# Two-layer modulated transformer with RWKV, latent attention, gated recurrence and feed-forward

A Trainium2 kernel in Tile, and a series of changes to it. Each change is traced through the code, then its result is given.

The kernel keeps the transposed activations as eight [128, 512] tiles `xT` and streams weights through the small pools `WR`, `WH` and `WL`, splitting each into a high and a low part so that three matmuls approximate one fp32 product. Layer 0 projects a normalised, modulated input, prepares four head pairs, writes masked chunk matrices into `A_all` and carries a state through eight chunks before the latent attention part; layer 1 has its own mixer, and feed-forward blocks use `ffn`. Matmuls accumulate in PSUM tiles, the vector and scalar engines evacuate and transform them, the GpSimd engine clears buffers, and DMAs bring inputs in. Every tile belongs to a tagged pool with a fixed number of slots, and the waits for the data follow from the recorded reads and writes of the tiles in code order.

## The inputs

The reference program's inputs, by name, type and shape:

~~~text
x: float32 [1, 512, 1024]
c: float32 [1, 1024]
positions: int32 [1, 512]
ada_w: float32 [2, 1024, 6144]
ada_b: float32 [2, 6144]
norm_mix: float32 [2, 1024]
norm_ffn: float32 [2, 1024]
w_in_even: float32 [1, 1024, 2464]
mla_q_norm: float32 [1, 384]
mla_w_uq: float32 [1, 384, 768]
mla_kv_norm: float32 [1, 256]
mla_w_ukv: float32 [1, 256, 1024]
rwkv_mu: float32 [1, 1792]
rwkv_w0: float32 [1, 512]
rwkv_w2: float32 [1, 64, 512]
rwkv_a0: float32 [1, 512]
rwkv_a2: float32 [1, 64, 512]
rwkv_g2: float32 [1, 128, 512]
rwkv_k_k: float32 [1, 512]
rwkv_k_a: float32 [1, 512]
rwkv_r_k: float32 [1, 8, 64]
rwkv_ln_w: float32 [1, 512]
rwkv_ln_b: float32 [1, 512]
w_out_even: float32 [1, 1024, 1024]
w_in_odd: float32 [1, 1024, 4096]
hg_lb_logits: float32 [2, 1024]
hg_out_norm: float32 [1, 128]
w_out_odd: float32 [1, 1024, 1024]
ffn_w_gate: float32 [2, 1024, 2816]
ffn_w_up: float32 [2, 1024, 2816]
ffn_w_down: float32 [2, 2816, 1024]
final_norm: float32 [1024]
~~~

## The kernel

This version passes the check below. Parts that the changes do not touch are left out, as marked.

~~~python
from contextlib import ExitStack
from itertools import cycle
import numpy as np
import concourse.bass as bass
import concourse.tile as tile
from concourse import mybir
F32 = mybir.dt.float32
F32R = mybir.dt.float32r
I32 = mybir.dt.int32
NX = 2
MJ, MK = 2, 1
HEAD_OUT = (1, 2, 2, 3)
ADA_A = [1, 2, 1, 0]
ADA_H = [1, 3, 2, 2, 5, 2, 1, 4]
BF16 = mybir.dt.bfloat16
U8 = mybir.dt.uint8
AF = mybir.ActivationFunctionType
ALU = mybir.AluOpType
AX = mybir.AxisListType
PSUM = bass.MemoryType.PSUM
P = 128
T = 512
D = 1024
KT = 8
NB = 4
HID = 2816
HT = 22
C_DEC = float(np.exp(-0.5))
EPS = 1e-6
SCALE = 96.0 ** -0.5
NEG = -1.0e30
TWO_PI = 6.283185307179586
PI2_A = 6.28125
MAGIC = 12582912.0
def _cut(v, bits):
    m, e = np.frexp(v)
    return float(np.ldexp(np.floor(m * 2.0 ** bits), e - bits))
PI2_B = _cut(TWO_PI - PI2_A, 11)
PI2_C = float(np.float32(TWO_PI - PI2_A - PI2_B))
INV_FREQ = np.array([
# ... lines 41 to 45 left out
    def __init__(self):
        self.at, self.n = {}, 0
    def add(self, name, n):
        self.at[name] = (self.n, n)
        self.n += n
PRM = Cols()
# ... lines 52 to 55 left out
CST = Cols()
for _n, _k in (("ident", 128), ("cent", 128), ("BB", 128), ("B2", 2)):
    CST.add(_n, _k)
MSK = Cols()
for _n, _k in (("rw", 256), ("hg", 80), ("diag", 32)):
    MSK.add(_n, _k)
def _const_arrays():
    c = np.zeros((P, CST.n), np.float32)
    m = np.zeros((P, MSK.n), np.float32)
    i = np.arange(P)
    def put(a, cols, name, v):
        o, n = cols.at[name]
        a[:, o:o + n] = v
# ... lines 69 to 87 left out
def _build(tc, I, out, dbg=None):
    nc = tc.nc
    with ExitStack() as ctx:
        _body(ctx, tc, nc, I, out, dbg or {})
def _body(ctx, tc, nc, I, out, dbg):
    V, S_, G, TE = nc.vector, nc.scalar, nc.gpsimd, nc.tensor
    cnt = [0]
    def nm(s):
        cnt[0] += 1
        return f"{s}_{cnt[0]}"
    def pools(stack, *specs, space=None):
        def make(bufs, n=T, dt=F32):
            tag = nm("p")
            kw = {"space": space} if space else {}
            pool = stack.enter_context(tc.tile_pool(name=tag, bufs=bufs, **kw))
            return lambda d=None: pool.tile([P, n], d or dt, tag=tag, name=nm("t"))
        return [make(*sp) if isinstance(sp, tuple) else make(sp) for sp in specs]
    cp = ctx.enter_context(tc.tile_pool(name="cp", bufs=1))
    WR, WH, WL = pools(ctx, (2, 1024), (2, 1024, F32R), (2, 1024, F32R))
    tp = ctx.enter_context(tc.tile_pool(name="tp", bufs=8))
    X_, = pools(ctx, 8)
    TB = {1: 4, 2: 4, 4: 8, 8: 6}
    def t_(n, dt=F32, own=""):
        return tp.tile([P, n], dt, tag=f"t{n}{own}", name=nm("t"), bufs=4 if own else TB[n])
    def dump(name, ap):
        if name in dbg:
            nc.sync.dma_start(out=dbg[name], in_=ap)
    def load(pool, name, n, dt=F32):
        t = pool.tile([P, n], dt, name="c_" + name)
        nc.sync.dma_start(out=t, in_=I[name])
        return t
    cond = cp.tile([P, D], F32, name="cond")
    nc.sync.dma_start(out=cond[0:1], in_=I["c"])
    condT = cp.tile([P, KT], F32, name="condT")
    nc.scalar.dma_start(out=condT, in_=I["cT"])
    cst = cp.tile([P, CST.n], F32, name="cst")
    nc.scalar.dma_start(out=cst[:, :P], in_=I["cst"][:, :P])
    xT = [X_() for _ in range(KT)]
    prm = cp.tile([P, PRM.n], F32, name="prm")
    ones, means = cp.tile([P, 1], F32, name="ones"), cp.tile([P, 2], F32, name="means")
    V.memset(ones, 1.0)
    V.memset(means[:, 0:1], 1.0 / 256)
    V.memset(means[:, 1:2], 1.0 / 384)
    msk = cp.tile([P, MSK.n], U8, name="msk")
    def pr(name, j=0, n=1):
        o, _ = PRM.at[name]
        return prm[:, o + j:o + j + n]
    def cs_(name):
        o, n = CST.at[name]
        return cst[:, o:o + n]
    def mk(name, j=0, n=None):
        o, w = MSK.at[name]
        return msk[:, o + j:o + j + (n or w)]
    ident = cs_("ident")
    blk = lambda b: slice(b * P, (b + 1) * P)
    c4 = lambda t: t.rearrange("p (c t) -> p c t", c=4)
    c8 = lambda t: t.rearrange("p (c t) -> p c t", c=8)
    def split(raw, hi, lo, n=T):
        S_.copy(hi[:, :n], raw[:, :n])
        V.tensor_tensor(out=lo[:, :n], in0=raw[:, :n], in1=hi[:, :n].bitcast(F32), op=ALU.subtract)
    wsets, wnext = [(WR, WH, WL)], [0]
    def wload(ap, n, keep=False):
        wnext[0] += 1
        R, H, L = wsets[wnext[0] % len(wsets)]
        raw = R()
        nc.sync.dma_start(out=raw[:, :n], in_=ap)
        hi, lo = H(), L()
        split(raw, hi, lo, n)
        return (hi, lo, raw) if keep else (hi, lo)
    def mm3(ps, w, offs, xs, first=True, last=True):
        n = len(offs)
        hi, lo = w
        for q, o in enumerate(offs):
            xh, xl = xs[q]
            a, b = hi[:, o:o + P], lo[:, o:o + P]
            TE.matmul(ps, a, xh, start=first and q == 0, stop=False)
            TE.matmul(ps, b, xh, start=False, stop=False)
            TE.matmul(ps, a, xl, start=False, stop=last and q == n - 1)
    OFF = [k * P for k in range(KT)]
    early = []
    def dense(PA, ap, xs):
        w = early.pop(0) if early else wload(ap, len(xs) * P)
        ps = PA()
        mm3(ps, w, OFF[:len(xs)], xs)
        return ps
    def rsqrt(src, n, mul, add, cap=None, own=""):
        v = t_(n, own=own)
        V.tensor_scalar(out=v, in0=src, scalar1=mul, scalar2=add, op0=ALU.mult, op1=ALU.add)
        y = t_(n, I32, own)
        V.tensor_scalar(out=y, in0=v.bitcast(I32), scalar1=-0.5, scalar2=float(0x5F3759DF), op0=ALU.mult, op1=ALU.add)
        y = y.bitcast(F32)
        a = t_(n, own=own)
        V.scalar_tensor_tensor(out=a, in0=y, scalar=-0.5, in1=y, op0=ALU.mult, op1=ALU.mult)
        V.tensor_tensor(out=a, in0=a, in1=v, op=ALU.mult)
        z = t_(n, own=own)
        V.scalar_tensor_tensor(out=z, in0=a, scalar=1.5, in1=y, op0=ALU.add, op1=ALU.mult)
        V.tensor_tensor(out=a, in0=z, in1=z, op=ALU.mult)
        V.tensor_tensor(out=a, in0=a, in1=v, op=ALU.mult)
        V.scalar_tensor_tensor(out=v, in0=a, scalar=-10.0 / 3.0, in1=a, op0=ALU.add, op1=ALU.mult)
        V.tensor_scalar(out=v, in0=v, scalar1=0.375, scalar2=1.875, op0=ALU.mult, op1=ALU.add)
        y = t_(n, own=own)
        V.tensor_tensor(out=y, in0=z, in1=v, op=ALU.mult)
        if cap is not None:
            V.tensor_single_scalar(out=y, in_=y, scalar=cap, op=ALU.min)
        return y
    def transpose4(ps, src):
        for b in range(NB):
            TE.transpose(ps[:, blk(b)], src[:, blk(b)], ident)
    class Stats:
        def __init__(self, n, alloc):
            self.n, self.alloc, self.acc, self.last = n, alloc, None, None
        def close(self):
            V.tensor_tensor(out=self.acc, in0=self.acc, in1=self.last, op=ALU.add)
            self.last = None
        def add(self, x):
            if self.acc is None:
                self.acc = self.last
            elif self.last is not None:
                V.tensor_tensor(out=self.acc, in0=self.acc, in1=self.last, op=ALU.add)
            self.last = self.alloc()
            S_.activation(self.last, x, AF.Square)
        def end(self, PB):
            ps = PB()
            ts = [t for t in (self.acc, self.last) if t is not None]
            for t in ts:
                for b in range(NB):
                    TE.matmul(ps[:, b:b + 1], t[:, blk(b)], ones, start=t is ts[0] and b == 0,
                              stop=t is ts[-1] and b == NB - 1)
            return rsqrt(ps[:, :NB], NB, 1.0 / self.n, EPS)
    def token_bc(y, PB):
        ps = PB()
        for b in range(NB):
            TE.matmul(ps[:, blk(b)], y[:, b:b + 1].to_broadcast([P, P]), ident, start=b == 0, stop=b == NB - 1)
        return ps
    S_.activation(cond[0:1], cond[0:1], AF.Silu)
    S_.activation(condT, condT, AF.Silu)
    half_b = cp.tile([P, 96], F32, name="half_b")
    mods = [cp.tile([P, 48], F32, name=f"mod{l}") for l in range(2)]
    gA = [[cp.tile([P, KT], F32, name=f"gA{l}{s}") for s in range(2)] for l in range(2)]
    def ada(l, j, alloc):
        a = t_(2, own="a")
        n, q = 0, 0
        while n < D:
            w = alloc()
            m = w.shape[1]
            nc.sync.dma_start(out=w, in_=I[f"ada{l}"][j, :, n:n + m])
            V.scalar_tensor_tensor(out=w, in0=w, scalar=1.0, in1=cond[:, n:n + m],
                                   op0=ALU.mult, op1=ALU.mult, accum_out=a[:, q:q + 1])
            n, q = n + m, q + 1
        i = 48 * l + j
        if q == 1:
            scales(l, j, a[:, 0:1], bias=pr("ada_b", i))
        else:
            scales(l, j, a, bias=half_b[:, i:i + 1], accum_out=mods[l][:, j:j + 1])
    def ada_pe(l, j, ap, w, ps):
        nc.sync.dma_start(out=w, in_=ap)
        for k in range(KT):
            TE.matmul(ps, w[:, blk(k)], condT[:, k:k + 1], start=k == 0, stop=k == KT - 1)
        scales(l, j, ps, bias=pr("ada_b", 48 * l + j))
    def scales(l, j, src, **kw):
        mod = mods[l][:, j:j + 1]
        S_.activation(mod if "accum_out" not in kw else src, src, AF.Identity, **kw)
        for s, name, o in ((0, "norm_mix", 8), (1, "norm_ffn", 32)):
            if o <= j < o + 8:
                g = pr(name, 8 * l + j - o)
                S_.activation(gA[l][s][:, j - o:j - o + 1], mod, AF.Identity, scale=g, bias=g)
    def mod_tile(l, s, k, rb, M_, H_):
        sh = 24 * s + k
        u = M_()
        V.scalar_tensor_tensor(out=u, in0=xT[k], scalar=gA[l][s][:, k:k + 1], in1=rb, op0=ALU.mult, op1=ALU.mult)
        b = mods[l][:, sh:sh + 1]
        hi, lo = H_(), H_()
        S_.activation(hi, u, AF.Identity, bias=b)
        V.scalar_tensor_tensor(out=lo, in0=u, scalar=b, in1=hi.bitcast(F32), op0=ALU.add, op1=ALU.subtract)
        return hi, lo
    def norm_h(l, s, y, M_, H_, PB):
        rb = token_bc(y, PB)
        return [mod_tile(l, s, k, rb, M_, H_) for k in range(KT)]
    def residual(ps, k, gate, stats):
        V.scalar_tensor_tensor(out=xT[k], in0=ps, scalar=gate, in1=xT[k], op0=ALU.mult, op1=ALU.add)
        if stats:
            stats.add(xT[k])
    def ahead(l, s, ap, nxt, xg, ps, bp, rb):
        hi, lo, raw = wload(ap, D, keep=True)
        for k in range(KT):
# ... lines 273 to 278 left out
        early.extend(wload(n, D) for n in nxt)
        def end():
            w = WR()
            t, rbs = w[:, :T], w[:, T:]
            S_.copy(rbs, rb)
            V.tensor_tensor(out=t, in0=ps, in1=rbs, op=ALU.mult)
            return t, b, rbs
        return end
    def scaled(l, s, k, alloc):
        g = gA[l][s][:, k:k + 1]
        hi, lo = alloc(), alloc()
        S_.activation(hi, xT[k], AF.Copy, scale=g)
        V.scalar_tensor_tensor(out=lo, in0=xT[k], scalar=g, in1=hi.bitcast(F32), op0=ALU.mult, op1=ALU.subtract)
        return hi, lo
    def ffn(l, rb, first, extra=(), nxt=None):
        with ExitStack() as st:
            M_, A_, AD = pools(st, 8, (22, T, F32R), (2, 1024))
            PA = lambda: next(banks)()
            todo = list(extra)
            due = [0.0]
            def more(n):
                due[0] += n
                while todo and due[0] >= 1:
                    due[0] -= 1
                    ada(*todo.pop(0), AD)
# ... lines 304 to 308 left out
            for half in range(2):
                acts = []
                for j in range(half * nh, half * nh + nh):
                    sg = M_()
                    if j == 0:
                        S_.activation(sg, first[0], AF.Silu, bias=first[1])
                    else:
                        S_.activation(sg, dense(PA, I[f"fg{l}"][j], hs), AF.Silu)
                    V.tensor_tensor(out=sg, in0=dense(PA, I[f"fu{l}"][j], hs), in1=sg, op=ALU.mult)
# ... lines 318 to 320 left out
                    more(MJ)
                for k in range(KT):
                    ps = PA()
                    o = half * nh * P
                    mm3(ps, wload(I[f"fd{l}"][k, :, o:o + 6 * P], 6 * P), OFF[:6], acts[:6], last=False)
                    mm3(ps, wload(I[f"fd{l}"][k, :, o + 6 * P:o + nh * P], 5 * P), OFF[:5], acts[6:], first=False)
                    residual(ps, k, mods[l][:, 40 + k:41 + k], half and stats)
                    if half and nxt is not None:
                        xg.append(scaled(l + 1, 0, k, H_))
                    more(MK)
            rb = token_bc(stats.end(PB), PB)
            return rb, ahead(l + 1, 0, nxt[0], nxt[1:], xg, PA(), PB(), rb) if nxt is not None else None
    later = iter(range(16, 40))
    def gates(n, alloc):
        for _ in range(n):
            ada(0, next(later), alloc)
    with ExitStack() as l0:
        AB, RP, M_ = pools(l0, (1, 8 * 1024), 21, 20)
        HR = lambda: M_(F32R)
        lp = l0.enter_context(tc.tile_pool(name="lp", bufs=1))
        yh = [None] * KT
        pairs = [None] * 4
        e_all = lp.tile([P, 32], F32, name="e_all")
        bv = [lp.tile([P, T], F32, name=f"bv{p}") for p in range(4)]
        causal = lp.tile([P, T], BF16, name="causal")
        trig = lp.tile([P, T], F32, name="trig")
        n = NB * 16
        w = M_()
        pos, freq = trig[:, :NB].bitcast(I32), w[:, 2 * n:2 * n + 16]
        nc.scalar.dma_start(out=pos, in_=I["pos"])
        nc.scalar.dma_start(out=freq, in_=I["freq"])
        for k in range(KT):
            nc.sync.dma_start(out=xT[k], in_=I["xT"][k])
            if k == 3:
                nc.sync.dma_start(out=prm, in_=I["prm"])
                V.tensor_single_scalar(out=half_b, in_=pr("ada_b", 0, 96), scalar=0.5, op=ALU.mult)
        onesr = M_()[0:1, :P]
        V.memset(onesr, 1.0)
        with ExitStack() as st:
            PC, = pools(st, 2, space=PSUM)
            for q in range(2):
                ps, cq = PC(), cond[:, q * T:(q + 1) * T]
                TE.matmul(ps, onesr, cq[0:1], start=True, stop=True)
                (V.tensor_copy if q else S_.copy)(cq, ps)
            posf = t_(4)
            V.tensor_copy(posf, pos)
            ang, turns = w[:, :n], w[:, n:2 * n]
            V.tensor_tensor(out=ang.rearrange("p (b f) -> p b f", b=NB), in0=posf.unsqueeze(2).to_broadcast([P, NB, 16]),
                            in1=freq.unsqueeze(1).to_broadcast([P, NB, 16]), op=ALU.mult)
            def reduce(turn, consts):
                V.tensor_scalar(out=turns, in0=ang, scalar1=1.0 / turn, scalar2=MAGIC, op0=ALU.mult, op1=ALU.add)
                V.tensor_scalar(out=turns, in0=turns, scalar1=-MAGIC, scalar2=None, op0=ALU.add)
                for c in consts:
                    V.scalar_tensor_tensor(out=ang, in0=turns, scalar=-c, in1=ang, op0=ALU.mult, op1=ALU.add)
            reduce(TWO_PI * 4096.0, [c * 4096.0 for c in (PI2_A, PI2_B, PI2_C)])
            reduce(TWO_PI, (PI2_A, PI2_B, PI2_C))
            small = ang.rearrange("p (b f) -> p b f", b=NB)
            ang, turns = trig[:, :4 * n], trig[:, 4 * n:]
            big = ang.rearrange("p (b s f) -> p b s f", b=NB, s=4)
            V.tensor_scalar(out=big[:, :, 0:2], in0=small.unsqueeze(2).to_broadcast([P, NB, 2, 16]),
                            scalar1=float(np.float32(np.pi / 2)), scalar2=None, op0=ALU.add)
            V.tensor_scalar(out=big[:, :, 2], in0=small, scalar1=-1.0, scalar2=None, op0=ALU.mult)
            V.tensor_copy(big[:, :, 3], small)
            reduce(TWO_PI, (TWO_PI,))
            V.tensor_scalar(out=ang, in0=ang, scalar1=3.1415925, scalar2=-3.1415925, op0=ALU.min, op1=ALU.max)
        A_all = AB()
        A5 = A_all.rearrange("p (e g w q f) -> p e g w q f", e=2, g=4, w=2, q=4)
        A4 = [A5[:, :, c // 2, c % 2] for c in range(8)]
        chunk = lambda t, c: t[c // 4][:, (c // 2 % 2) * 256 + (c % 2) * P:(c // 2 % 2) * 256 + (c % 2) * P + P]
        SCA, = pools(l0, (1, 1024))
        with ExitStack() as ph:
            RT, = pools(ph, 9)
            pp = ph.enter_context(tc.tile_pool(name="pp", bufs=1))
            omu = pp.tile([P, 14], F32, name="omu")
            V.tensor_scalar(out=omu, in0=pr("mu", 0, 14), scalar1=-1.0, scalar2=1.0, op0=ALU.mult, op1=ALU.add)
            oka = pp.tile([P, 4], F32, name="oka")
            V.tensor_scalar(out=oka, in0=pr("k_a", 0, 4), scalar1=-1.0, scalar2=1.0, op0=ALU.mult, op1=ALU.add)
            rst = pp.tile([P, T], F32, name="rst")
            G.memset(rst, 1.0)
            G.memset(c8(rst)[:, :, 0:1], 0.0)
            def shifted(j, ps, alloc):
                o = alloc()
                S_.activation(o, ps, AF.Copy, scale=omu[:, j:j + 1])
                V.scalar_tensor_tensor(out=o[:, 1:], in0=ps[:, :T - 1], scalar=pr("mu", j), in1=o[:, 1:],
                                       op0=ALU.mult, op1=ALU.add)
                return o
            hs = []
            with ExitStack() as st:
                PA, PP = pools(st, 6, 2, space=PSUM)
                ss, cols = PP(), PP()
                for k in range(KT):
                    sq = M_()
                    S_.activation(sq, xT[k], AF.Square)
                    for b in range(NB):
                        TE.matmul(ss[:, b:b + 1], sq[:, blk(b)], ones, start=k == 0 and b == 0,
                                  stop=k == KT - 1 and b == NB - 1)
                first = lambda j, i: ada_pe(0, j, I["ada0p"][i], A_all[:, 1024 * i:1024 * i + 1024], cols[:, i:i + 1])
                first(8, 0)
                w = wload(I["win0a"][0], 768)
                first(0, 1)
                rb = token_bc(rsqrt(ss[:, :NB], NB, 1.0 / D, EPS), PP)
                ps6 = [PA() for _ in range(6)]
                for k in range(KT):
                    if k == 1:
                        first(9, 2)
                        first(1, 3)
                    elif k:
                        ada(0, 8 + k, RP)
                        ada(0, k, RP)
                    hs.append(mod_tile(0, 0, k, rb, M_, HR))
                    w = w if k == 0 else wload(I["win0a"][k], 768)
                    for j in range(6):
                        mm3(ps6[j], w, [j * P], [hs[k]], first=k == 0, last=k == KT - 1)
                pre = {j: shifted(j, ps6[j], RT if j == 0 else RP if j in (1, 4) else X_) for j in (5, 4, 0, 2, 3, 1)}
            G.memset(A_all, 0.0)
            PS, PT, PO = pools(l0, 2, 1, 1, space=PSUM)
            PP, PA1, PA2 = pools(ph, 1, 1, 2, space=PSUM)
            banks = cycle((PA2, PA2, PA1))
            PA = lambda: next(banks)()
            nc.sync.dma_start(out=cst[:, P:], in_=I["cst"][:, P:])
            g2 = load(lp, "g2", T)
            w = RT()
            nc.sync.dma_start(out=w, in_=I["causal"])
            V.tensor_copy(causal, w)
            w2a2 = load(pp, "w2a2", T)
            for o in range(0, MSK.n, T):
                n = min(T, MSK.n - o)
                w = RT()
                nc.sync.dma_start(out=w[:, :n], in_=I["msk"][:, o:o + n])
                V.tensor_copy(msk[:, o:o + n], w[:, :n])
            def rw_prep(p, d, wa):
                k, r, v = d["k"], d["r"], d["v"]
                zw = PT()
                TE.matmul(zw, w2a2[0:64, blk(p)], wa[0:64], start=True, stop=True)
                sw = RT()
                S_.activation(sw, zw, AF.Sigmoid, bias=pr("w0", p))
                za = PO()
                TE.matmul(za, w2a2[64:128, blk(p)], wa[64:128], start=True, stop=True)
                a = RT()
                S_.activation(a, za, AF.Sigmoid, bias=pr("a0", p))
                cs = RT()
                S_.activation(cs, k, AF.Square, scale=pr("k_k", p))
                ss = PP()
                for b in range(NB):
                    TE.matmul(ss[:, 2 * b:2 * b + 2], cs[:, blk(b)], cs_("B2"), start=b == 0, stop=b == NB - 1)
                ri = rsqrt(ss[:, :8], 8, 1.0, 0.0, cap=1e12)
                V.tensor_copy(c8(cs), ri.unsqueeze(2).to_broadcast([P, 8, 64]))
                yield
                rb = PP()
                transpose4(rb, cs)
                kk = RT()
                V.scalar_tensor_tensor(out=kk, in0=k, scalar=pr("k_k", p), in1=rb, op0=ALU.mult, op1=ALU.mult)
                pi = RT()
                V.tensor_tensor_scan(pi, rst, sw, 0.0, ALU.mult, ALU.add)
                mid = t_(8)
                V.tensor_copy(mid.unsqueeze(2), c8(pi)[:, :, 31:32])
                V.tensor_tensor(out=c8(pi), in0=c8(pi), in1=mid.unsqueeze(2).to_broadcast([P, 8, 64]),
                                op=ALU.subtract)
                pw = sw
                S_.activation(pw, pi, AF.Exp, scale=-C_DEC)
                S_.activation(pi, pi, AF.Exp, scale=C_DEC)
                pm, pn = t_(8), t_(8)
                S_.activation(pm, mid, AF.Exp, scale=C_DEC)
                S_.activation(pn, mid, AF.Exp, scale=-C_DEC)
                V.tensor_tensor(out=e_all[:, 8 * p:8 * p + 7].unsqueeze(2), in0=c8(pw)[:, 0:7, 63:64],
                                in1=pn[:, 1:8].unsqueeze(2), op=ALU.mult)
                k2 = cs
                S_.activation(k2, a, AF.Identity, scale=pr("k_a", p), bias=oka[:, p:p + 1])
                V.tensor_tensor(out=k2, in0=k2, in1=k, op=ALU.mult)
                rk = k
                V.scalar_tensor_tensor(out=rk, in0=r, scalar=pr("r_k", p), in1=k2, op0=ALU.mult, op1=ALU.mult)
                yield
                bp = PP()
                TE.matmul(bp, cs_("BB"), rk, start=True, stop=True)
                V.tensor_tensor(out=bv[p], in0=bp, in1=v, op=ALU.mult)
                S_.activation(bv[p], bv[p], AF.Identity, bias=pr("ln_b", p))
                ar, bk = [RP(), RP()], [RP(), RP()]
                g2v = lambda t, q: t[:, 256 * q:256 * q + 256].rearrange("p (g t) -> p g t", g=2)
                g4v = lambda t, q: t[:, 256 * q:256 * q + 256].rearrange("p (g w t) -> p g w t", g=2, w=2)
                inner = lambda t: t.rearrange("p (g x) -> p g x", g=2)[:, :, 64:192]
                inner4 = lambda t: t.rearrange("p (g w t) -> p g w t", g=2, w=4)[:, :, 1:3, :]
                outer = lambda t: t.rearrange("p (g w t) -> p g w t", g=2, w=4)[:, :, 0:4:3, :]
                for q in range(2):
                    V.tensor_tensor(out=inner(ar[q])[:, :, 1:], in0=g2v(kk, q)[:, :, 1:],
                                    in1=g2v(pw, q)[:, :, :P - 1], op=ALU.mult)
                    V.tensor_tensor(out=inner4(ar[q])[:, :, :, 0:1], in0=g4v(kk, q)[:, :, :, 0:1],
                                    in1=pm[:, 4 * q:4 * q + 4].rearrange("p (g w) -> p g w", g=2).unsqueeze(3),
                                    op=ALU.mult)
                    V.tensor_tensor(out=outer(ar[q]), in0=g4v(r, q), in1=g4v(pw, q), op=ALU.mult)
                V.scalar_tensor_tensor(out=kk, in0=kk, scalar=-1.0, in1=a, op0=ALU.mult, op1=ALU.mult)
                for q in range(2):
                    V.tensor_tensor(out=inner(bk[q]), in0=g2v(kk, q), in1=g2v(pi, q), op=ALU.mult)
                    V.tensor_tensor(out=outer(bk[q]), in0=g4v(k2, q), in1=g4v(pi, q), op=ALU.mult)
                pairs[p] = dict(ar=ar, bk=bk, v=v)
            sc = SCA()
            sc5 = sc.rearrange("p (j g h) -> p g h j", j=32, g=4)
            def a_mats(p):
                for hp in range(2):
                    rows = slice(64 * hp, 64 * hp + 64)
                    for w in range(2):
                        ps = (PT, PO)[w]()
                        for g in range(4):
                            c = 2 * g + w
                            TE.matmul(ps[:, blk(g)], chunk(pairs[p]["bk"], c)[rows], chunk(pairs[p]["ar"], c)[rows],
                                      start=g == 0, stop=g == 3)
                        dst = A5[:, hp, :, w, p]
                        V.copy_predicated(dst, mk("rw", P * w, P).unsqueeze(1).to_broadcast([P, 4, P]), c4(ps))
                        o = 64 - 64 * w
                        for b in range(2):
                            rr = slice(o + 32 * b, o + 32 * b + 32)
                            S_.copy(sc5[rr, :, 4 * hp + p], dst[rr, :, o + 32 * b:o + 32 * b + 32])
            proj = lambda j, alloc: pre[j] if j < 6 else shifted(j, dense(PA, I["win0"][j - 6], hs), alloc)
            wa = proj(0, RT)
            S_.activation(wa[0:64], wa[0:64], AF.Tanh)
            todo = iter(())
            for p in range(4):
                d = {}
                d["k"] = proj(2 + 3 * p, X_)
                next(todo, None)
                d["r"] = proj(3 + 3 * p, X_)
                for _ in todo:
                    pass
                if p:
                    a_mats(p - 1)
                d["v"] = proj(4 + 3 * p, RP)
                if p == 0:
                    sg = proj(1, RP)
                    S_.activation(sg, sg, AF.Sigmoid)
                todo = rw_prep(p, d, wa)
                next(todo)
                gates(ADA_A[p], RP)
            for _ in todo:
                pass
            a_mats(3)
        with ExitStack() as ph:
            RM, = pools(ph, 4)
            Rm = []
            with ExitStack() as st:
                SC, GS = pools(st, (2, 1024), (2, 256))
                tmp_, = pools(st, (2, 1024))
                PG, = pools(st, 2, space=PSUM)
# ... lines 562 to 565 left out
                def at(t, row, col, *dims):
                    return bass.AP(tensor=t.tensor, offset=t.offset + 32 * row + col,
                                   ap=[list(t.ap[0])] + [list(d) for d in dims])
# ... lines 569 to 620 left out
            with ExitStack() as st:
                XS, YS, YN, UV, BN, SN = pools(st, 1, 2, 1, 3, 2, (2, 256))
                PX, PU, PT_ = pools(st, 2, 1, 1, space=PSUM)
# ... lines 624 to 629 left out
                def natural(g):
                    ps = PT_()
                    for p in range(4):
                        TE.matmul(ps[:, blk(p)], pairs[p]["v"][:, blk(g)], cs_("cent"), start=p == 0, stop=p == 3)
                    ev, od = UV(), UV()
                    S_.copy(ev[0:64], ps[0:64])
                    S_.copy(od[64:128], ps[64:128])
                    G.memset(ev[64:128], 0.0)
                    G.memset(od[0:64], 0.0)
                    return ev, od
# ... lines 640 to 680 left out
                def finish(c, uv, xy, yo, ys):
                    yrow = slice(yo, yo + 64)
                    for h in range(8):
                        TE.matmul(xy[yrow, h64(h)], A4[c][:, h % 2, h // 2, yrow], uv[:, h64(h)],
                                  start=c == 0 and h == 0, stop=h == 7, tile_position=(0, yo))
                    S_.copy(ys[yrow], xy[yrow])
                def group_norm(g, ys):
                    b8 = lambda t: t.unsqueeze(2).to_broadcast([P, 8, 64])
                    sq = YN()
                    S_.activation(sq, ys, AF.Square)
                    var = t_(8)
                    V.tensor_reduce(out=var, in_=c8(sq), axis=AX.X, op=ALU.add)
                    rs = rsqrt(var, 8, 1.0 / 64, 64e-5)
                    V.tensor_tensor(out=c8(ys), in0=c8(ys), in1=b8(rs), op=ALU.mult)
                    ps = PT_()
                    transpose4(ps, ys)
                    yf = YN()
                    for p in range(4):
                        V.scalar_tensor_tensor(out=yf[:, blk(p)], in0=ps[:, blk(p)], scalar=pr("ln_w", p),
                                               in1=bv[p][:, blk(g)], op0=ALU.mult, op1=ALU.add)
                    ps = PT_()
                    for p in range(4):
                        TE.matmul(ps[:, blk(p)], g2[:, blk(p)], sg[:, blk(g)], start=p == 0, stop=p == 3)
                    V.tensor_tensor(out=yf, in0=yf, in1=ps, op=ALU.mult)
                    for p in range(4):
                        hi, lo = yh[4 + p]
                        S_.copy(hi[:, blk(g)], yf[:, blk(p)])
                        V.tensor_tensor(out=lo[:, blk(g)], in0=yf[:, blk(p)], in1=hi[:, blk(g)].bitcast(F32),
                                        op=ALU.subtract)
                def keys(c):
                    ps = PT_()
                    for p in range(4):
                        TE.transpose(ps[:, blk(p)], chunk(pairs[p]["bk"], c), ident)
                    bn = BN()
                    S_.copy(bn, ps)
                    return bn
                nat = {}
                bns = {}
                done = None
                for c in range(8):
                    if c % 2 == 0:
                        nat[c // 2] = natural(c // 2)
                        ys = YS()
                    uv = nat[c // 2][c % 2]
                    bn = keys(c) if c < 7 else None
                    xy, yo = chain(c, uv, bn)
                    if done:
                        group_norm(*done)
                        done = None
                    finish(c, uv, xy, yo, ys)
                    if c % 2:
                        done = (c // 2, ys)
                group_norm(*done)
        sin = X_()
        S_.activation(sin.rearrange("p (b w s) -> p b w s", b=NB, w=2),
                      trig[:, :256].rearrange("p (b s) -> p b s", b=NB).unsqueeze(2).to_broadcast([P, NB, 2, 64]), AF.Sin)
        ps = PO()
        transpose4(ps, sin)
        S_.copy(trig, ps)
        dump("trig", trig)
        lat = []
        sums = PO()
        for j in range(5):
            ps = dense(PS, I["winl"][j], hs)
            gain = pr("kv_norm", j) if j < 2 else pr("q_norm", j - 2)
            hi, lo = (HR(), HR()) if j < 2 else (X_(F32R), X_(F32R))
            S_.activation(hi, ps, AF.Copy, scale=gain)
            V.scalar_tensor_tensor(out=lo, in0=ps, scalar=gain, in1=hi.bitcast(F32), op0=ALU.mult, op1=ALU.subtract)
            lat.append((hi, lo))
            sq = X_()
            S_.activation(sq, ps, AF.Square)
            q = 0 if j < 2 else 1
            for b in range(NB):
                TE.matmul(sums[:, 4 * q + b:4 * q + b + 1], sq[:, blk(b)], means[:, q:q + 1],
                          start=j == 0 and b == 0, stop=j == 4 and b == NB - 1)
        ckv, cq = lat[:2], lat[2:]
        ps = dense(PS, I["winl"][5], hs)
        kr = M_()
        S_.copy(kr[0:64], ps[0:64])
        rkq = lp.tile([P, 12], F32, name="rkq")
        rs = rsqrt(sums[:, :8], 8, 1.0, EPS, own="l")
        V.tensor_copy(rkq[:, :8], rs)
        V.tensor_single_scalar(out=rkq[:, 8:12], in_=rs[:, 4:8], scalar=-SCALE, op=ALU.mult)
        V.tensor_tensor(out=kr[0:64], in0=kr[0:64], in1=trig[0:64], op=ALU.mult)
        kr4, em = PS(), M_()
        nc.sync.dma_start(out=em[0:64, :P], in_=I["E"])
        TE.matmul(kr4, em[0:64, :P], kr[0:64], start=True, stop=True)
        kT = [M_(), M_()]
        for q in range(2):
            rope = slice(64, 128) if q == 0 else slice(0, 64)
            S_.copy(kT[q][rope], kr4[rope])
        wv = wload(I["wv"], 1024)
        vn = [M_() for _ in range(NB)]
        for b in range(NB):
            ps = PS()
# ... lines 776 to 844 left out
        PR, = pools(l0, 4, space=PSUM)
        xs = []
        def out_rwkv(n):
            for _ in range(n):
                k = len(xs)
                x = RP()
                nc.sync.dma_start(out=x, in_=I["xT"][k])
                ps = dense(PR, I["wo0"][k, :, T:], yh[4:])
                V.scalar_tensor_tensor(out=x, in0=ps, scalar=mods[0][:, 16 + k:17 + k], in1=x,
                                       op0=ALU.mult, op1=ALU.add)
                xs.append(x)
# ... lines 856 to 880 left out
    H_, = pools(ctx, (16, T, F32R))
    PA, PB, PC, PD = pools(ctx, 3, 2, 2, 1, space=PSUM)
# ... lines 883 to 885 left out
    with ExitStack() as l1:
        M_, R_, C_, Z_, N_, D_, O_ = pools(l1, 8, 10, 8, (4, 256), (2, P), (2, P), (16, T, F32R))
        lp = l1.enter_context(tc.tile_pool(name="lp1", bufs=1))
        lb, olb = lp.tile([P, 8], F32, name="lb"), lp.tile([P, 8], F32, name="olb")
# ... lines 890 to 924 left out
        def hg_mix(h, f, kk, q, vt, gt):
# ... lines 926 to 979 left out
            S = None
            for c in range(NB):
# ... lines 982 to 985 left out
                if c < NB - 1:
# ... lines 987 to 994 left out
                    S = n
# ... lines 996 to 1019 left out
    with ExitStack() as st:
        M_, = pools(st, 12)
        for k in range(KT):
            o = M_()
            V.scalar_tensor_tensor(out=o, in0=xT[k], scalar=pr("final_norm", k), in1=rb, op0=ALU.mult, op1=ALU.mult)
            nc.sync.dma_start(out=out[k], in_=o)
def _tiles(w, cols=None):
    k, n = w.shape
    return w.reshape(k // P, P, n // P, P).transpose(2, 1, 0, 3).reshape(n // P, P, k)
def _layout(x, c, positions, ada_w, ada_b, norm_mix, norm_ffn, w_in_even, mla_q_norm, mla_w_uq, mla_kv_norm,
            mla_w_ukv, rwkv_mu, rwkv_w0, rwkv_w2, rwkv_a0, rwkv_a2, rwkv_g2, rwkv_k_k, rwkv_k_a, rwkv_r_k,
            rwkv_ln_w, rwkv_ln_b, w_out_even, w_in_odd, hg_lb_logits, hg_out_norm, w_out_odd, ffn_w_gate,
# ... lines 1032 to 1080 left out
def kernel(**inputs):
# ... lines 1082 to 1085 left out
    I = {k: nc.dram_tensor(f"in_{k}", v.shape, mybir.dt.from_np(v.dtype), kind="ExternalInput").ap()
         for k, v in arrays.items()}
    out = nc.dram_tensor("out_0", (KT, P, T), F32, kind="ExternalOutput").ap()
# ... lines 1089 to 1094 left out
~~~

## The check

Each version is built for the chip and then run in the instruction-level simulator with its race detector on. The run must end, and the outputs must be finite and agree with the reference within bounds. A version can fail by a data race (a PSUM bank conflict among them), a semaphore race, a deadlock, NaN or inf, wrong values, a read of memory that it has not written, or a refusal by the build. The simulator fills memory that was never written with NaN and refuses most reads of bytes that still belong to an earlier tile. Tile gives a tile its slot at its first write; tiles of one tag take their slots in the order in which the code first writes them, while other ready work may be reordered; a deadlock over slots is found when the kernel is built.

## Change 1, to the kernel above

~~~diff
--- before.py
+++ after.py
@@ -118,12 +118,13 @@
         return t
     cond = cp.tile([P, D], F32, name="cond")
     nc.sync.dma_start(out=cond[0:1], in_=I["c"])
-    condT = cp.tile([P, KT], F32, name="condT")
-    nc.scalar.dma_start(out=condT, in_=I["cT"])
+    condT = load(cp, "cT", KT)
     cst = cp.tile([P, CST.n], F32, name="cst")
-    nc.scalar.dma_start(out=cst[:, :P], in_=I["cst"][:, :P])
+    nc.sync.dma_start(out=cst[:, :P], in_=I["cst"][:, :P])
     xT = [X_() for _ in range(KT)]
-    prm = cp.tile([P, PRM.n], F32, name="prm")
+    for k in range(KT):
+        nc.sync.dma_start(out=xT[k], in_=I["xT"][k])
+    prm = load(cp, "prm", PRM.n)
     ones, means = cp.tile([P, 1], F32, name="ones"), cp.tile([P, 2], F32, name="means")
     V.memset(ones, 1.0)
     V.memset(means[:, 0:1], 1.0 / 256)
@@ -222,6 +223,7 @@
     S_.activation(cond[0:1], cond[0:1], AF.Silu)
     S_.activation(condT, condT, AF.Silu)
     half_b = cp.tile([P, 96], F32, name="half_b")
+    V.tensor_single_scalar(out=half_b, in_=pr("ada_b", 0, 96), scalar=0.5, op=ALU.mult)
     mods = [cp.tile([P, 48], F32, name=f"mod{l}") for l in range(2)]
     gA = [[cp.tile([P, KT], F32, name=f"gA{l}{s}") for s in range(2)] for l in range(2)]
     def ada(l, j, alloc):
@@ -344,16 +346,6 @@
         bv = [lp.tile([P, T], F32, name=f"bv{p}") for p in range(4)]
         causal = lp.tile([P, T], BF16, name="causal")
         trig = lp.tile([P, T], F32, name="trig")
-        n = NB * 16
-        w = M_()
-        pos, freq = trig[:, :NB].bitcast(I32), w[:, 2 * n:2 * n + 16]
-        nc.scalar.dma_start(out=pos, in_=I["pos"])
-        nc.scalar.dma_start(out=freq, in_=I["freq"])
-        for k in range(KT):
-            nc.sync.dma_start(out=xT[k], in_=I["xT"][k])
-            if k == 3:
-                nc.sync.dma_start(out=prm, in_=I["prm"])
-                V.tensor_single_scalar(out=half_b, in_=pr("ada_b", 0, 96), scalar=0.5, op=ALU.mult)
         onesr = M_()[0:1, :P]
         V.memset(onesr, 1.0)
         with ExitStack() as st:
@@ -362,6 +354,11 @@
                 ps, cq = PC(), cond[:, q * T:(q + 1) * T]
                 TE.matmul(ps, onesr, cq[0:1], start=True, stop=True)
                 (V.tensor_copy if q else S_.copy)(cq, ps)
+            n = NB * 16
+            w, full = M_(), M_()
+            pos, freq = full[:, :NB].bitcast(I32), w[:, 2 * n:2 * n + 16]
+            nc.sync.dma_start(out=pos, in_=I["pos"])
+            nc.sync.dma_start(out=freq, in_=I["freq"])
             posf = t_(4)
             V.tensor_copy(posf, pos)
             ang, turns = w[:, :n], w[:, n:2 * n]
@@ -375,7 +372,7 @@
             reduce(TWO_PI * 4096.0, [c * 4096.0 for c in (PI2_A, PI2_B, PI2_C)])
             reduce(TWO_PI, (PI2_A, PI2_B, PI2_C))
             small = ang.rearrange("p (b f) -> p b f", b=NB)
-            ang, turns = trig[:, :4 * n], trig[:, 4 * n:]
+            ang, turns = full[:, :4 * n], full[:, 4 * n:]
             big = ang.rearrange("p (b s f) -> p b s f", b=NB, s=4)
             V.tensor_scalar(out=big[:, :, 0:2], in0=small.unsqueeze(2).to_broadcast([P, NB, 2, 16]),
                             scalar1=float(np.float32(np.pi / 2)), scalar2=None, op0=ALU.add)
@@ -383,6 +380,13 @@
             V.tensor_copy(big[:, :, 3], small)
             reduce(TWO_PI, (TWO_PI,))
             V.tensor_scalar(out=ang, in0=ang, scalar1=3.1415925, scalar2=-3.1415925, op0=ALU.min, op1=ALU.max)
+            sin = M_()
+            S_.activation(sin.rearrange("p (b w s) -> p b w s", b=NB, w=2),
+                          ang.rearrange("p (b s) -> p b s", b=NB).unsqueeze(2).to_broadcast([P, NB, 2, 64]), AF.Sin)
+            ps = PC()
+            transpose4(ps, sin)
+            S_.copy(trig, ps)
+            dump("trig", trig)
         A_all = AB()
         A5 = A_all.rearrange("p (e g w q f) -> p e g w q f", e=2, g=4, w=2, q=4)
         A4 = [A5[:, :, c // 2, c % 2] for c in range(8)]
@@ -414,21 +418,17 @@
                     for b in range(NB):
                         TE.matmul(ss[:, b:b + 1], sq[:, blk(b)], ones, start=k == 0 and b == 0,
                                   stop=k == KT - 1 and b == NB - 1)
-                first = lambda j, i: ada_pe(0, j, I["ada0p"][i], A_all[:, 1024 * i:1024 * i + 1024], cols[:, i:i + 1])
-                first(8, 0)
-                w = wload(I["win0a"][0], 768)
-                first(0, 1)
                 rb = token_bc(rsqrt(ss[:, :NB], NB, 1.0 / D, EPS), PP)
                 ps6 = [PA() for _ in range(6)]
                 for k in range(KT):
-                    if k == 1:
-                        first(9, 2)
-                        first(1, 3)
-                    elif k:
-                        ada(0, 8 + k, RP)
-                        ada(0, k, RP)
+                    for j in (8 + k, k):
+                        if k < 2:
+                            i = 2 * k + (j < 8)
+                            ada_pe(0, j, I["ada0p"][i], A_all[:, 1024 * i:1024 * i + 1024], cols[:, i:i + 1])
+                        else:
+                            ada(0, j, RP)
                     hs.append(mod_tile(0, 0, k, rb, M_, HR))
-                    w = w if k == 0 else wload(I["win0a"][k], 768)
+                    w = wload(I["win0a"][k], 768)
                     for j in range(6):
                         mm3(ps6[j], w, [j * P], [hs[k]], first=k == 0, last=k == KT - 1)
                 pre = {j: shifted(j, ps6[j], RT if j == 0 else RP if j in (1, 4) else X_) for j in (5, 4, 0, 2, 3, 1)}
@@ -731,13 +731,6 @@
                     if c % 2:
                         done = (c // 2, ys)
                 group_norm(*done)
-        sin = X_()
-        S_.activation(sin.rearrange("p (b w s) -> p b w s", b=NB, w=2),
-                      trig[:, :256].rearrange("p (b s) -> p b s", b=NB).unsqueeze(2).to_broadcast([P, NB, 2, 64]), AF.Sin)
-        ps = PO()
-        transpose4(ps, sin)
-        S_.copy(trig, ps)
-        dump("trig", trig)
         lat = []
         sums = PO()
         for j in range(5):
~~~

This change moves the input loads to the sync queue and mostly earlier, computes the sine table `trig` at the start using tiles `full` and `sin`, and folds the `ada_pe` calls into the k loop. Two things are to be checked: whether `ss`, `rb` and `cols` can share the two slots of `PP` in their first-write order, and whether `ident` and `ang` are complete before `trig` is built.

The matmuls over the squares write `ss` first. `token_bc` then writes `rb`, and `cols` is first written by `ada_pe` at k = 0, so three tiles claim the two slots of `PP` in the order `ss`, `rb`, `cols`. The last read of `ss` is the opening `V.tensor_scalar` in `rsqrt`, and `rb` is built from that result, so the slot of `ss` is free when `cols` asks for it. `rb` keeps the other slot through `mod_tile` for k = 0 to 7. Columns 0 to 3 of `cols` are filled by whole groups of eight matmuls in turn, and each `start` clears status bits, not the earlier columns' data. The two slots suffice.

`ident` is columns 0 to 127 of `cst`, the part that the `cst[:, :P]` DMA loads. `pos` is copied to `posf` before `ang` reuses its columns of `full`. The three writes to `big` cover s = 0 to 3, all 256 columns of `ang`. `sin` repeats them to 512 columns, `transpose4(ps, sin)` fills four blocks, and `S_.copy(trig, ps)` takes every one. Each read depends on its recorded write, so `trig` is complete.

Verdict: it passes the check.

Result: the version passed the check.

## Change 2, on top of change 1

~~~diff
--- before.py
+++ after.py
@@ -122,9 +122,7 @@
     cst = cp.tile([P, CST.n], F32, name="cst")
     nc.sync.dma_start(out=cst[:, :P], in_=I["cst"][:, :P])
     xT = [X_() for _ in range(KT)]
-    for k in range(KT):
-        nc.sync.dma_start(out=xT[k], in_=I["xT"][k])
-    prm = load(cp, "prm", PRM.n)
+    prm = cp.tile([P, PRM.n], F32, name="prm")
     ones, means = cp.tile([P, 1], F32, name="ones"), cp.tile([P, 2], F32, name="means")
     V.memset(ones, 1.0)
     V.memset(means[:, 0:1], 1.0 / 256)
@@ -223,7 +221,6 @@
     S_.activation(cond[0:1], cond[0:1], AF.Silu)
     S_.activation(condT, condT, AF.Silu)
     half_b = cp.tile([P, 96], F32, name="half_b")
-    V.tensor_single_scalar(out=half_b, in_=pr("ada_b", 0, 96), scalar=0.5, op=ALU.mult)
     mods = [cp.tile([P, 48], F32, name=f"mod{l}") for l in range(2)]
     gA = [[cp.tile([P, KT], F32, name=f"gA{l}{s}") for s in range(2)] for l in range(2)]
     def ada(l, j, alloc):
@@ -346,6 +343,16 @@
         bv = [lp.tile([P, T], F32, name=f"bv{p}") for p in range(4)]
         causal = lp.tile([P, T], BF16, name="causal")
         trig = lp.tile([P, T], F32, name="trig")
+        n = NB * 16
+        w, full = M_(), M_()
+        pos, freq = full[:, :NB].bitcast(I32), w[:, 2 * n:2 * n + 16]
+        nc.sync.dma_start(out=pos, in_=I["pos"])
+        nc.sync.dma_start(out=freq, in_=I["freq"])
+        for k in range(KT):
+            nc.sync.dma_start(out=xT[k], in_=I["xT"][k])
+            if k == 3:
+                nc.sync.dma_start(out=prm, in_=I["prm"])
+                V.tensor_single_scalar(out=half_b, in_=pr("ada_b", 0, 96), scalar=0.5, op=ALU.mult)
         onesr = M_()[0:1, :P]
         V.memset(onesr, 1.0)
         with ExitStack() as st:
@@ -354,11 +361,6 @@
                 ps, cq = PC(), cond[:, q * T:(q + 1) * T]
                 TE.matmul(ps, onesr, cq[0:1], start=True, stop=True)
                 (V.tensor_copy if q else S_.copy)(cq, ps)
-            n = NB * 16
-            w, full = M_(), M_()
-            pos, freq = full[:, :NB].bitcast(I32), w[:, 2 * n:2 * n + 16]
-            nc.sync.dma_start(out=pos, in_=I["pos"])
-            nc.sync.dma_start(out=freq, in_=I["freq"])
             posf = t_(4)
             V.tensor_copy(posf, pos)
             ang, turns = w[:, :n], w[:, n:2 * n]
~~~

This change moves the `pos`, `freq`, `xT` and `prm` loads, and the `half_b` computation, to the start of the `l0` block. Two things are to be checked: whether every read of `prm` and `xT` comes after the DMA that writes it, and whether `w` and `full` keep their `M_` slots and contents from their loads until the angle computation has read them.

`prm` is only allocated near the top. The instructions traced next touch `ones`, `means`, `cond` and `condT`; `pr` merely slices, and `ada` and `scales` read `prm`, and `mod_tile` reads `xT`, only when they are called. In the load loop, `nc.sync.dma_start(out=prm, in_=I["prm"])` stands at k == 3 directly in front of the instruction that fills `half_b`, so that read has a recorded writer and waits for its completion. `omu`, `oka` and the calls of `scales` follow. The same loop loads all eight `xT[k]`, and `S_.activation(sq, xT[k], AF.Square)` comes after it. Every read follows its write.

`M_` has 20 slots. Up to the angle computation its tiles are `w`, `full` and the one behind `onesr`, three in all, so neither loaded tile is displaced. The loops in between bind k, q, `ps` and `cq`, not `w`, `full` or n = 64. `freq` lies in columns 128 to 143 of `w`, clear of `ang` and `turns` in columns 0 to 127. `pos`, columns 0 to 3 of `full`, is copied into `posf` before `big` overwrites them. The loaded values are intact when read.

Verdict: it passes the check.

Result: the version passed the check.

## Change 3, on top of change 1

~~~diff
--- before.py
+++ after.py
@@ -399,6 +399,7 @@
             V.tensor_scalar(out=omu, in0=pr("mu", 0, 14), scalar1=-1.0, scalar2=1.0, op0=ALU.mult, op1=ALU.add)
             oka = pp.tile([P, 4], F32, name="oka")
             V.tensor_scalar(out=oka, in0=pr("k_a", 0, 4), scalar1=-1.0, scalar2=1.0, op0=ALU.mult, op1=ALU.add)
+            G.memset(A_all, 0.0)
             rst = pp.tile([P, T], F32, name="rst")
             G.memset(rst, 1.0)
             G.memset(c8(rst)[:, :, 0:1], 0.0)
@@ -411,28 +412,20 @@
             hs = []
             with ExitStack() as st:
                 PA, PP = pools(st, 6, 2, space=PSUM)
-                ss, cols = PP(), PP()
+                stats = Stats(D, M_)
                 for k in range(KT):
-                    sq = M_()
-                    S_.activation(sq, xT[k], AF.Square)
-                    for b in range(NB):
-                        TE.matmul(ss[:, b:b + 1], sq[:, blk(b)], ones, start=k == 0 and b == 0,
-                                  stop=k == KT - 1 and b == NB - 1)
-                rb = token_bc(rsqrt(ss[:, :NB], NB, 1.0 / D, EPS), PP)
+                    stats.add(xT[k])
+                stats.close()
+                rb = token_bc(stats.end(PP), PP)
                 ps6 = [PA() for _ in range(6)]
                 for k in range(KT):
-                    for j in (8 + k, k):
-                        if k < 2:
-                            i = 2 * k + (j < 8)
-                            ada_pe(0, j, I["ada0p"][i], A_all[:, 1024 * i:1024 * i + 1024], cols[:, i:i + 1])
-                        else:
-                            ada(0, j, RP)
+                    ada(0, 8 + k, RP)
+                    ada(0, k, RP)
                     hs.append(mod_tile(0, 0, k, rb, M_, HR))
                     w = wload(I["win0a"][k], 768)
                     for j in range(6):
                         mm3(ps6[j], w, [j * P], [hs[k]], first=k == 0, last=k == KT - 1)
                 pre = {j: shifted(j, ps6[j], RT if j == 0 else RP if j in (1, 4) else X_) for j in (5, 4, 0, 2, 3, 1)}
-            G.memset(A_all, 0.0)
             PS, PT, PO = pools(l0, 2, 1, 1, space=PSUM)
             PP, PA1, PA2 = pools(ph, 1, 1, 2, space=PSUM)
             banks = cycle((PA2, PA2, PA1))
~~~

This change sums the squares through `Stats`, computes all sixteen first modulation columns with `ada` instead of `ada_pe` for some, and clears `A_all` earlier. Two things are to be checked: whether `stats.close()` followed by `stats.end(PP)` counts each of the eight squares exactly once, and whether `A_all` is still zero outside the masked entries when `a_mats` and `finish` use it.

The first `add` leaves `acc` empty and puts square 0 in `last`. The second moves square 0 into `acc` and puts square 1 in `last`. Each of the remaining six adds `last` into `acc` and then replaces it, so after eight calls `acc` holds squares 0 to 6 and `last` holds square 7. `stats.close()` adds square 7 and sets `last` to None. In `end`, the list `ts` therefore has one entry, and its four matmuls, with `start` on b = 0 only, sum that entry into four columns of one bank. Each square counts once, and `PP` serves just this tile and `rb`, two tiles for two slots.

In the version it starts from, `ada_pe` put weights into columns 0 to 4095 of `A_all`, which needed clearing afterwards. All sixteen columns now come from `ada(0, 8 + k, RP)` and `ada(0, k, RP)`, whose DMAs fill `RP` tiles. `G.memset(A_all, 0.0)` is thus the tile's first write. The `V.copy_predicated` in `a_mats` writes the same tile later, is ordered behind the memset, and changes only selected elements. The copies into `sc5` and the matmuls of `finish` read zeros everywhere else.

Verdict: it passes the check.

Result: the version passed the check.

## Change 4, on top of change 2

~~~diff
--- before.py
+++ after.py
@@ -221,6 +221,7 @@
     S_.activation(cond[0:1], cond[0:1], AF.Silu)
     S_.activation(condT, condT, AF.Silu)
     half_b = cp.tile([P, 96], F32, name="half_b")
+    V.tensor_single_scalar(out=half_b, in_=pr("ada_b", 0, 96), scalar=0.5, op=ALU.mult)
     mods = [cp.tile([P, 48], F32, name=f"mod{l}") for l in range(2)]
     gA = [[cp.tile([P, KT], F32, name=f"gA{l}{s}") for s in range(2)] for l in range(2)]
     def ada(l, j, alloc):
~~~

This change adds a computation of `half_b` from `pr("ada_b", 0, 96)` directly after the `half_b` tile is created, and keeps the later one. Two things are to be checked: whether `half_b` holds half of `ada_b` whenever `scales` receives it as a bias, and whether the `prm` columns that the added instruction reads have been written by that point.

The later `V.tensor_single_scalar(out=half_b, ...)`, kept at k == 3 of the load loop, writes all 96 columns of `half_b` again, right behind the DMA that fills `prm`. `scales` gets `half_b[:, i:i + 1]` only through `ada`, which is first called in the projection loop at k = 2, well after that second write. Both writes go to one tile on one engine and are ordered as written, so the bias is half of `ada_b` whenever it is used.

In the version it starts from, `prm = cp.tile([P, PRM.n], F32, name="prm")` only allocates. The added instruction is traced ahead of the `l0` block, while `nc.sync.dma_start(out=prm, in_=I["prm"])` is traced inside it. The read therefore has no earlier writer to wait for; the dependency runs the other way, and the DMA must wait until this read is over. The 96 `ada_b` columns are read while `prm` has never been written, and the simulator refuses that.

On a chip the first result would be overwritten before use, so the outputs would not depend on it.

Verdict: it reads memory that it has not written, or goes out of bounds.

Result: the version read memory that it had not written, or went out of bounds.

~~~text
RuntimeError: Attempt to read data for sbuf tensor prm_87 (id: 17) accessed memory that's uninitialized
~~~

## Change 5, on top of change 2

~~~diff
--- before.py
+++ after.py
@@ -413,28 +413,20 @@
             hs = []
             with ExitStack() as st:
                 PA, PP = pools(st, 6, 2, space=PSUM)
-                ss, cols = PP(), PP()
+                stats = Stats(D, M_)
                 for k in range(KT):
-                    sq = M_()
-                    S_.activation(sq, xT[k], AF.Square)
-                    for b in range(NB):
-                        TE.matmul(ss[:, b:b + 1], sq[:, blk(b)], ones, start=k == 0 and b == 0,
-                                  stop=k == KT - 1 and b == NB - 1)
-                rb = token_bc(rsqrt(ss[:, :NB], NB, 1.0 / D, EPS), PP)
+                    stats.add(xT[k])
+                stats.close()
+                rb = token_bc(stats.end(PP), PP)
                 ps6 = [PA() for _ in range(6)]
                 for k in range(KT):
-                    for j in (8 + k, k):
-                        if k < 2:
-                            i = 2 * k + (j < 8)
-                            ada_pe(0, j, I["ada0p"][i], A_all[:, 1024 * i:1024 * i + 1024], cols[:, i:i + 1])
-                        else:
-                            ada(0, j, RP)
+                    ada(0, 8 + k, RP)
+                    ada(0, k, RP)
                     hs.append(mod_tile(0, 0, k, rb, M_, HR))
                     w = wload(I["win0a"][k], 768)
                     for j in range(6):
                         mm3(ps6[j], w, [j * P], [hs[k]], first=k == 0, last=k == KT - 1)
                 pre = {j: shifted(j, ps6[j], RT if j == 0 else RP if j in (1, 4) else X_) for j in (5, 4, 0, 2, 3, 1)}
-            G.memset(A_all, 0.0)
             PS, PT, PO = pools(l0, 2, 1, 1, space=PSUM)
             PP, PA1, PA2 = pools(ph, 1, 1, 2, space=PSUM)
             banks = cycle((PA2, PA2, PA1))
~~~

This change sums the squares through `Stats`, uses `ada` for every early modulation column, and removes the `G.memset` of `A_all` that followed the projections. Two things are to be checked: whether the elements of `A_all` that `copy_predicated` leaves unselected hold zero when `a_mats` and `finish` read them, and whether the close and end of `stats` include each square exactly once.

`A_all` had two sources of contents ahead of `a_mats` in the version it starts from: the weight DMAs of `ada_pe` and then `G.memset(A_all, 0.0)` over all 8192 columns. The change replaces the first by `ada(0, 8 + k, RP)` and `ada(0, k, RP)`, which load into `RP` tiles, and deletes the second. The first write is now `V.copy_predicated(dst, ...)` in `a_mats(0)`, at hp = 0 and w = 0. It stores `c4(ps)` only where `mk("rw", 0, P)` selects, so every unselected element of `dst` stays unwritten.

The next use is `S_.copy(sc5[rr, :, 4 * hp + p], dst[rr, :, o + 32 * b:o + 32 * b + 32])`. With o = 64 and b = 0 it reads rows 64 to 95 and columns 64 to 95 of each of four blocks, without a mask, so whatever the predicate left unselected there is read unwritten. The simulator stops at this read of `A_all`; `finish` would also feed such elements to matmuls.

`Stats` is in order: after eight `add` calls `acc` holds squares 0 to 6, `close` adds square 7 and empties `last`, and `end` sums one tile.

Verdict: it reads memory that it has not written, or goes out of bounds.

Result: the version read memory that it had not written, or went out of bounds.

~~~text
RuntimeError: Attempt to read data for sbuf tensor t_25_176 (id: 40) accessed memory that's partially uninitialized
~~~
